# A change to a kernel

A Trainium2 kernel in raw Bass. Each change is traced through the code before it is run; then its result is given, and at the end why.

## The inputs

From the reference program:

~~~python
D_MODEL = 1024
BATCH = 1
SEQ = 512
DEPTH = 1
DEC_BATCH = 8
DEC_SEQ = 4
PAST_LEN = 256
PAGE_SIZE = 128
GDN_HEADS = 8
GDN_HEAD_DIM = 64
GDN_WIDTH = GDN_HEADS * GDN_HEAD_DIM
CONV_WIDTH = 4
CONV_DIM = 3 * GDN_WIDTH
GDN_CHUNK = 64
FOX_HEADS = 8
FOX_HEAD_DIM = 64
FOX_WIDTH = FOX_HEADS * FOX_HEAD_DIM
Q_BLOCK = 128
N_EXPERTS = 64
N_GROUPS = 8
TOPK_GROUPS = 4
TOP_K = 8
EXPERT_FF = 256
SHARED_FF = 256
ROUTED_SCALE = 2.5
DEEPNORM_ALPHA = (2.0 * DEPTH) ** 0.25
DEEPNORM_BETA = (8.0 * DEPTH) ** -0.25
LN_EPS = 1e-5
RMS_EPS = 1e-6
IN_SIZES = (CONV_DIM, GDN_WIDTH, GDN_HEADS, GDN_HEADS, FOX_WIDTH, FOX_WIDTH, FOX_WIDTH, FOX_HEADS, D_MODEL, D_MODEL)
N_IN = sum(IN_SIZES)
kernel_name = 'hybrid_gdn_fox_moe_deepnorm_adaln_step'
~~~

The reference program's inputs, by name, type and shape:

~~~text
x_prompt: float32 [1, 512, 1024]
x_sample: float32 [8, 4, 1024]
c_prompt: float32 [1, 1024]
c_sample: float32 [8, 1024]
cache_k: float32 [1, 20, 128, 8, 64]
cache_v: float32 [1, 20, 128, 8, 64]
cache_logf: float32 [1, 20, 128, 8]
state_ssm: float32 [1, 8, 8, 64, 64]
state_conv: float32 [1, 8, 3, 1536]
page_table: int32 [8, 2]
w_ada: float32 [1, 1024, 6144]
b_ada: float32 [1, 6144]
w_in: float32 [1, 1024, 5656]
conv_w: float32 [1, 4, 1536]
gdn_a_log: float32 [1, 8]
gdn_dt_bias: float32 [1, 8]
gdn_norm_g: float32 [1, 64]
fox_f_bias: float32 [1, 8]
w_branch_a: float32 [1, 512, 1024]
w_branch_b: float32 [1, 512, 1024]
w_out: float32 [1, 1024, 1024]
ln1_g: float32 [1, 1024]
ln1_b: float32 [1, 1024]
w_router: float32 [1, 1024, 64]
router_bias: float32 [1, 64]
w_gate: float32 [1, 64, 1024, 256]
w_up: float32 [1, 64, 1024, 256]
w_down: float32 [1, 64, 256, 1024]
ws_gate: float32 [1, 1024, 256]
ws_up: float32 [1, 1024, 256]
ws_down: float32 [1, 256, 1024]
ln2_g: float32 [1, 1024]
ln2_b: float32 [1, 1024]
~~~

## The kernel

This version passes the check below. Parts that the changes do not touch are left out, as marked.

~~~python
import numpy as np
import concourse.bass as bass
from concourse import mybir
F32 = mybir.dt.float32
I32 = mybir.dt.int32
U32 = mybir.dt.uint32
ALU = mybir.AluOpType
ACT = mybir.ActivationFunctionType
AX = mybir.AxisListType
P = 128
D = 1024
KD = D // P
SEQ = 512
DB, DS = 8, 4
NS_TOK = DB * DS
PT = SEQ // P
NT = PT + 1
TOK = SEQ + NS_TOK
HALF = TOK // 2
TOKS = [P] * PT + [NS_TOK]
H, HD = 8, 64
W = H * HD
CW = W // P
CONV, CT = 4, 3 * W // P
E, GRP, TOPG, TOPK = 64, 8, 4, 8
# ... lines 26 to 29 left out
SCALE = HD ** -0.5
# ... lines 31 to 33 left out
SLOT = 4096
NRING = 3
COL = dict(qkv=0, z=3 * W, b=4 * W, a=4 * W + H, q=4 * W + 2 * H, k=5 * W + 2 * H, v=6 * W + 2 * H,
           f=7 * W + 2 * H, ga=7 * W + 3 * H, gb=7 * W + 3 * H + D)
# ... lines 38 to 50 left out
for blk in range(4):
    heavy, wide, three = iter(range(2)), iter(range(3)), iter(range(3))
    for kind in ("TNXPWTWXPTWN" if blk == 0 else ("XPTWNWTXPTWN", "XPTWTWNXPTW")[blk % 2]):
# ... lines 54 to 61 left out
        elif kind == "W":
# ... lines 63 to 74 left out
class Tick:
    live = []
    def __init__(self, nc, name):
        self.sem, self.n = nc.alloc_semaphore(name), 0
        Tick.live.append(self)
    def inc(self, ins, by=1):
        ins.then_inc(self.sem, by)
        self.n += by
        return self.n
# ... lines 84 to 87 left out
def build(nc, A, O):
    Tick.live.clear()
    sb = nc.alloc_sbuf_tensor("arena", [P, 53200], F32)
    bank = [nc.alloc_psum_tensor(f"bank{i}", [P, 512], F32) for i in range(8)]
    def at(off, *dims, p=P, dt=None):
        size = int(np.prod(dims))
        v = sb[0:p, off:off + size]
        if dt is not None:
            v = v.bitcast(dt)
        if len(dims) > 1:
            names = "abcde"[:len(dims)]
            v = v.rearrange(f"p ({' '.join(names)}) -> p {' '.join(names)}",
                            **{n: d for n, d in zip(names, dims)})
        return v
# ... lines 102 to 110 left out
    T1 = NRING * SLOT
# ... lines 112 to 115 left out
    oTb = at(X0 + 11520, CW, TOK)
# ... lines 117 to 124 left out
    ident, causneg, cumU, ones = const(P), const(P), const(P), const(P)
# ... lines 126 to 138 left out
    bias24, nega, normg = const(24), const(H), const(HD)
# ... lines 140 to 145 left out
    nm, rsum, rinv = const(PT * H), const(PT * H), const(PT * H)
    p16_at = c
    lfp = const(DB * NPG, H)
    T2 = c
# ... lines 150 to 161 left out
    LATER = []
# ... lines 163 to 171 left out
    def send_until(sp, n):
        while sent[0] < min(n, len(stream)):
            i = sent[0]
            src, cols = stream[i]
            if i >= NRING:
                sp.wait_ge(*last_use[i - NRING])
            loaded[i % NRING].inc(sp.dma_start(slot[i % NRING][:, 0:KD * cols].rearrange(
                "p (k n) -> p k n", k=KD), src), 16)
# ... lines 180 to 185 left out
    def load_later(sp, j):
        src, b = LATER[j]
        later_in[b].inc(sp.dma_start(later_slot[b].rearrange("p (k n) -> p k n", k=KD), src), 16)
# ... lines 189 to 195 left out
    call = at(T1, D, p=DB + 1)
    modT = at(T1 + 1400, 2 * KD, DB + 1)
# ... lines 198 to 204 left out
    def modulate(dve, g):
        step = chained(dve, vch)
# ... lines 207 to 210 left out
        by = lambda k0: modT[:, k0 + 4 * g:k0 + 4 * g + 4, 1:DB + 1].unsqueeze(3).to_broadcast([P, 4, DB, DS])
# ... lines 212 to 219 left out
    with nc.Block() as block:
        @block.gpsimd
        def _(pool):
# ... lines 223 to 229 left out
            fill(ident, (1.0, 0.0), (eq, 0, 1, [[-1, P]]))
# ... lines 231 to 258 left out
            for cc in range(CW):
                own = n4[NS_TOK * cc:NS_TOK * cc + NS_TOK]
# ... lines 261 to 264 left out
        def _(act):
# ... lines 266 to 271 left out
            for t in range(NT):
                n = TOKS[t]
                for half in range(2):
                    act.wait_ge(xT_mm.sem, 2 * t + half + 1)
                    src = bank[4 + (2 * t + half) % 4][:, 0:4 * n].rearrange("p (k n) -> p k n", k=4)
                    xT_sb.inc(nc.scalar.copy(hT[:, 4 * half:4 * half + 4, t * P:t * P + n], src))
# ... lines 278 to 281 left out
            small.inc(act.dma_start(normg, A["gdn_norm_g"].broadcast_to([P, HD])), 16)
# ... lines 283 to 285 left out
        def _(pe):
            pe.wait_ge(cload.sem, 32)
            pe.wait_ge(const_done.sem, 1)
            for k in range(KD):
                mm = nc.tensor.transpose(bank[4][:, k * 9:k * 9 + 9], call[:, k * P:(k + 1) * P], ident[0:DB + 1, 0:DB + 1])
# ... lines 291 to 303 left out
            for t in range(NT):
                n = TOKS[t]
                for half in range(2):
# ... lines 307 to 309 left out
                    for k in range(4):
                        kk = 4 * half + k
                        mm = nc.tensor.transpose(bank[4 + j % 4][:, k * n:(k + 1) * n], x_tm[0:n, t, kk * P:(kk + 1) * P], ident[0:n, 0:n])
# ... lines 313 to 326 left out
        def _(dve):
# ... lines 328 to 337 left out
            def take_modT(i):
                dve.wait_ge(modT_mm.sem, i + 1)
                at_ = 4 * MOD_ORDER[i]
                src = bank[4 + i][:, 0:36].rearrange("p (k n) -> p k n", k=4)
                done(modT_sb, nc.vector.tensor_scalar(modT[:, at_:at_ + 4, :], src, float(at_ >= KD), None, ALU.add))
# ... lines 343 to 353 left out
    fq, fk = at(T1, CW, TOK), at(T1 + 2176, CW, TOK)
    k_tm, v_tm = at(T1 + 4352, NT, W), at(T1 + 6912, NT, W)
# ... lines 356 to 364 left out
    def feature_major(w, m, rhs, pair, kt=KD):
        for i in range(2):
            for k in range(kt):
                mm = nc.tensor.matmul(pair[i][:, 0:HALF], w[:, k, m * P:(m + 1) * P],
# ... lines 369 to 376 left out
    def token_major(out, t, lhs, w, cols, kt=KD):
# ... lines 378 to 381 left out
    def keep_warm(out, n):
        for _ in range(n):
            nc.tensor.matmul(out, ident, ident, start=True, stop=True)
    with nc.Block() as block:
        @block.tensor
        def _(pe):
# ... lines 388 to 408 left out
            def values(t):
                pe.wait_ge(fk_sb.sem, t // 2 + 1)
                fv_mm.inc(token_major(bank[t].ap(), t, hT, w, slice(0, W)) if t < PT else sample_major(bank[t], hT, w))
# ... lines 412 to 414 left out
            def key_rows(t):
                pe.wait_ge(fv_sb.sem, t + 1)
                n = TOKS[t]
                for cc in range(CW):
                    mm = nc.tensor.transpose(bank[t][0:n, cc * P:(cc + 1) * P], fk[:, cc, t * P:t * P + n], ident)
# ... lines 420 to 444 left out
            keep_warm(bank[7][:, P:2 * P], 7)
# ... lines 446 to 451 left out
        def _(act):
# ... lines 453 to 457 left out
            def take_values(t):
                act.wait_ge(fv_mm.sem, t + 1)
                for rows, cols in QUARTERS if t == PT else [(slice(0, P), slice(0, W))]:
                    ins = nc.scalar.copy(v_tm[0:TOKS[t], t, cols], bank[t][rows, 0:cols.stop - cols.start])
                    ach.inc(ins) if cols.stop < W else fv_sb.inc(ins)
# ... lines 463 to 478 left out
        def _(dve):
# ... lines 480 to 487 left out
            b24 = lambda n: bias24[0:n].unsqueeze(1)
            src = bank[7][:, 0:24 * PT].rearrange("p (t n) -> p t n", t=PT)
            step(nc.vector.tensor_tensor(sm[:, 0:PT, :], src, b24(P).to_broadcast([P, PT, 24]), ALU.add))
            gate_y.inc(nc.vector.tensor_tensor(sm[0:NS_TOK, PT, :], bank[7][0:NS_TOK, 24 * PT:24 * NT], bias24[0:NS_TOK], ALU.add))
            dve.wait_ge(gate_l.sem, 1)
            step(nc.vector.tensor_scalar(beta, spt[:, 0, :, 0:H], 1.0, None, ALU.add))
            step(nc.vector.reciprocal(beta, beta))
            gate_y.inc(nc.vector.tensor_scalar(spt[:, 1], spt[:, 1], 1.0, None, ALU.add))
            dve.wait_ge(gate_l.sem, 2)
            lf_done.inc(nc.vector.scalar_tensor_tensor(logf, sm[:, :, 16:24], 0.0, spt[:, 2, :, 16:24], ALU.min, ALU.subtract))
            step(nc.vector.scalar_tensor_tensor(gdec, sm[:, :, 8:16], 0.0, spt[:, 2, :, 8:16], ALU.max, ALU.add))
            step(nc.vector.scalar_tensor_tensor(gdec, gdec, -1.0, nega.unsqueeze(1).to_broadcast([P, NT, H]), ALU.mult, ALU.mult))
            for t in range(NT):
                dve.wait_ge(ktm_mm.sem, t + 1)
# ... lines 502 to 513 stand in the diff
    SAMP = DB * (CONV - 1 + DS)
    PRE = CONV - 1 + SEQ
    NH = DB * (CONV - 1)
    qkv_tm, z_tm = at(0, NT, 3 * W), at(T1 + 4352, NT, W)
    pre = [at(X0 + 9472 + 572 * i, PRE + SAMP) for i in range(2)]
    post, post_s = [at(X0 + 10616, SEQ), at(X0 + 4096, SEQ)], at(7680, CT, NS_TOK)
    hist, histT = at(T2 + 6096, 3 * W, p=NH + CONV), at(T1 + 11520, CT, NH + CONV)
    cnew = at(T1 + 11892, CT, CONV - 1 + NH)
    hist_load, row_zero, conv_sum, conv_act = (Tick(nc, n) for n in ("history_loaded", "rows_zeroed", "conv_summed", "conv_silu"))
    conv_e, conv_th = at(T2 + 6096, TOK), Tick(nc, "conv_tanh")
    hist_half = Tick(nc, "taps_halved")
    HALVED = len(JOBS) // 4 - 2
# ... lines 526 to 529 left out
    def open_bank(pe, group, ring):
        b = ring[taken[0] % len(ring)]
        taken[0] += 1
        n = bank_filled[b].n + 1
        if n > 1:
            pe.wait_ge(bank_read[b].sem, n - 1)
        group_at[group] = (b, n)
        return bank[b]
    def close_bank(group, mm):
        bank_filled[group_at[group][0]].inc(mm)
    def filled(eng, group):
        b, n = group_at[group]
        eng.wait_ge(bank_filled[b].sem, n)
        return bank[b]
    def read(group, ins):
        bank_read[group_at[group][0]].inc(ins)
# ... lines 546 to 550 left out
    def projection(pe, m, half, part, ring):
        g = ("in", m, half)
        if part == 0:
            open_bank(pe, g, ring)
# ... lines 555 to 561 left out
        if part:
            close_bank(g, mm)
    def gate_z(pe, t, part, ring):
        g, n = ("z", t), TOKS[t]
        if part == 0:
            open_bank(pe, g, ring)
# ... lines 568 to 570 left out
        for k in range(2 * part, 2 * part + 2):
            for rows, cols in QUARTERS if t == PT else [(slice(0, P), slice(0, W))]:
                mm = nc.tensor.matmul(out[rows, 0:cols.stop - cols.start], hT[:, k, t * P:t * P + n], w[:, k, cols],
                                      start=k == 0, stop=k == KD - 1)
        if part == 3:
            close_bank(g, mm)
    def conv_rows(pe, m, ring):
        pe.wait_ge(conv_act.sem, m + 1)
        out = open_bank(pe, ("rows", m), ring)
        for t in range(PT):
            mm = nc.tensor.transpose(out[:, t * P:(t + 1) * P], post[m % 2][:, t * P:(t + 1) * P], ident)
        close_bank(("rows", m), mm)
    def sample_rows(pe, i, ring):
        pe.wait_ge(conv_act.sem, 4 * i + 4)
        out = open_bank(pe, ("sample rows", i), ring)
        for j in range(4):
            mm = nc.tensor.transpose(out[0:NS_TOK, j * P:(j + 1) * P], post_s[:, 4 * i + j, :], ident)
        close_bank(("sample rows", i), mm)
    def conv_in(act, m, half):
        run, seqs = windows(pre[m % 2])
        src = filled(act, ("in", m, half))
        if half == 0:
            if m >= 2:
                act.wait_ge(conv_sum.sem, m - 1)
            read(("in", m, 0), nc.scalar.copy(run[:, CONV - 1:CONV - 1 + HALF], src[:, 0:HALF]))
            return
        step = chained(act, ach)
        step(nc.scalar.copy(run[:, CONV - 1 + HALF:PRE], src[:, 0:SEQ - HALF]))
        step(nc.scalar.copy(seqs[:, :, 0:CONV - 1], histT[:, m, 0:NH].rearrange("p (b i) -> p b i", b=DB)))
        read(("in", m, 1), nc.scalar.copy(seqs[:, :, CONV - 1:], src[:, SEQ - HALF:HALF].rearrange("p (b t) -> p b t", b=DB)))
# ... lines 601 to 611 left out
        step = chained(dve, vch)
# ... lines 613 to 615 left out
    def conv_part(dve, m, i):
        step = chained(dve, vch)
# ... lines 618 to 630 left out
        else:
            step(nc.vector.scalar_tensor_tensor(out, run[:, i:i + SEQ], wi, out, ALU.mult, ALU.add))
            ins = nc.vector.scalar_tensor_tensor(outs, seqs[:, :, i:i + DS], wi, outs, ALU.mult, ALU.add)
            done(conv_sum, ins) if i == CONV - 1 else step(ins)
    def take_rows(dve, m):
        src = filled(dve, ("rows", m))
        read(("rows", m), nc.vector.tensor_copy(qkv_tm[:, 0:PT, m * P:(m + 1) * P], src.ap().rearrange("p (t n) -> p t n", t=PT)))
        was_read(dve, ("rows", m))
    def load_pages(sp, b):
        for g in range(NPG):
            page = sp.value_load(A["page_table"][b:b + 1, g:g + 1], min_val=0, max_val=NPHYS - 1)
            for i, name in enumerate(("cache_k", "cache_v")):
                kv_load[b % NKV].inc(sp.dma_start(KV[b % NKV][:, NPG * i + g, :].unsqueeze(1), A[name][0, bass.ds(page, 1)].rearrange(
                    "a p h d -> p a (h d)")), 16)
    RING, SB = (5, 6), (bank[0], bank[1], bank[7])
    with nc.Block() as block:
        @block.tensor
        def _(pe):
            def scores(j):
                t, h = JOBS[j]
                if j + 1 >= len(SB):
                    pe.wait_ge(s_exp.sem, j + 1 - len(SB) + 1)
                n, low, high = P * (t + 1), slice(0, HD), slice(HD, P)
                even, odd = (SB[i % len(SB)][:, 0:n] for i in (j, j + 1))
                q, k = fq[:, h // 2, t * P:(t + 1) * P], fk[:, h // 2, 0:n]
                nc.tensor.matmul(even, q[low], k[low], start=True, stop=False)
# ... lines 657 to 670 stand in the diff
                    mm = nc.tensor.transpose(bank[2 + j % 2][:, s * P:(s + 1) * P], prob[j % 2][:, s, :], ident)
                pT_mm.inc(mm)
            scores(0)
            pe.wait_ge(hist_load.sem, 32)
            n = NH + CONV
            out = open_bank(pe, "history", RING)
            for m in range(CT):
                mm = nc.tensor.transpose(out[:, m * n:(m + 1) * n], hist[:, m * P:(m + 1) * P], ident[0:n, 0:n])
            close_bank("history", mm)
            prob_transposes(0)
            scores(2)
            for j, (t, h) in enumerate(JOBS):
                m = j // 4
                projection(pe, m, j % 4 // 2, j % 2, RING)
                if j + 1 < len(JOBS):
                    prob_transposes(j + 1)
                if j % 2 and j + 3 < len(JOBS):
# ... lines 688 to 705 stand in the diff
            hist_load.inc(sp.dma_start(hist[NH:NH + CONV, :], A["conv_w"][0]), 16)
            kp = A["k_prompt"][0, 0].rearrange("(t p) h d -> p t (h d)", p=P)
            stored.inc(sp.dma_start(kp, k_tm[:, 0:PT, :]), 16)
            stored.inc(sp.dma_start(A["k_sample"][0].rearrange("b t h d -> (b t) (h d)"), k_tm[0:NS_TOK, PT, :]), 16)
            vp = A["v_prompt"][0, 0].rearrange("(t p) h d -> p t (h d)", p=P)
            stored.inc(sp.dma_start(vp, v_tm[:, 0:PT, :]), 16)
            stored.inc(sp.dma_start(A["v_sample"][0].rearrange("b t h d -> (b t) (h d)"), v_tm[0:NS_TOK, PT, :]), 16)
            stored.inc(sp.dma_start(A["logf_prompt"][0, 0].rearrange("(t p) h -> p t h", p=P), logf[:, 0:PT, :]), 16)
            stored.inc(sp.dma_start(A["logf_sample"][0].rearrange("b t h -> (b t) h"), logf[0:NS_TOK, PT, :]), 16)
            for b in range(NKV):
                load_pages(sp, b)
            for b in range(DB):
                for g in range(NPG):
                    page = sp.value_load(A["page_table"][b:b + 1, g:g + 1], min_val=0, max_val=NPHYS - 1)
                    lf_load.inc(sp.dma_start(lfp[:, b * NPG + g, :].unsqueeze(1), A["cache_logf"][0, bass.ds(page, 1)].rearrange("a p h -> p a h")), 16)
            for m, j in ((3, 2), (7, 3)):
                filled(sp, ("in", m, 1))
                load_projection(sp, j)
# ... lines 724 to 738 stand in the diff
                diag = SB[j % len(SB)][:, t * P:(t + 1) * P]
                step(nc.vector.tensor_tensor(diag, diag, causneg, ALU.add))
# ... lines 741 to 751 stand in the diff
                if m >= 2 and j % 4 == 1:
# ... lines 753 to 764 stand in the diff
                    act.wait_ge(pT_mm.sem, j - 1)
                t = JOBS[j][0]
                n = P * (t + 1)
                s_exp.inc(nc.scalar.activation(prob[j % 2][:, 0:t + 1, :].rearrange("p s n -> p (s n)"), SB[j % len(SB)][:, 0:n], ACT.Exp,
                                               bias=nm[:, j:j + 1], accum_out=rsum[:, j:j + 1]))
            exponentials(0)
            src = filled(act, "history")
            read("history", nc.scalar.copy(histT, src[:, 0:CT * (NH + CONV)].rearrange("p (m n) -> p m n", m=CT)))
            was_read(act, "history")
            taps = histT[:, 0:HALVED, NH:NH + CONV]
            hist_half.inc(nc.scalar.mul(taps, taps, 0.5))
            for j, (t, h) in enumerate(JOBS):
                if j + 1 < len(JOBS):
# ... lines 778 to 792 stand in the diff
        @block.gpsimd
        def _(pool):
            step = chained(pool, gch)
            row_zero.inc(pool.memset(qkv_tm[:, PT, :], 0.0))
            for i in range(2):
                row_zero.inc(pool.memset(pre[i][:, 0:CONV - 1], 0.0))
            for cc in range(CW):
                for par in range(2):
                    r = slice(HD * par, HD * par + HD)
                    dst = QB[r].rearrange("p (b c t) h -> p b c t h", b=DB, c=CW)[:, :, cc, :, 2 * cc + par]
                    step(nc.gpsimd.tensor_copy(dst, fq[r, cc, SEQ:TOK].rearrange("p (b t) -> p b t", b=DB)))
# ... lines 804 to 806 left out
    kT = [at(T1 + 9472 + 1024 * i, CW, NPG * P) for i in range(2)]
# ... lines 808 to 811 left out
    group = lambda cc: slice(NS_TOK * cc, NS_TOK * cc + NS_TOK)
# ... lines 813 to 820 left out
    with nc.Block() as block:
        @block.tensor
        def _(pe):
# ... lines 824 to 834 left out
            def score(b):
# ... lines 836 to 838 left out
                for cc in range(CW):
                    for g in range(NPG):
                        at_ = 256 * (cc % 2) + P * g
                        mm = nc.tensor.transpose(bank[cc // 2][:, at_:at_ + P], KV[b % NKV][:, g, cc * P:(cc + 1) * P], ident)
# ... lines 843 to 856 left out
                q = lambda cc: QB[:, (b * CW + cc) * DS:(b * CW + cc + 1) * DS, :].rearrange("p t h -> p (t h)")
                for cc in range(CW):
                    nc.tensor.matmul(past[group(cc)], q(cc), kT[b % 2][:, cc, :], start=True, stop=False)
                for cc in range(CW):
                    nc.tensor.matmul(past[group(cc)], EH, suf[b % 2], start=False, stop=True)
                for cc in range(CW):
                    nc.tensor.matmul(new[group(cc)], q(cc), fk[:, cc, SEQ:TOK], start=True, stop=False)
                for cc in range(CW):
                    mm = nc.tensor.matmul(new[group(cc)], EH, nF[:, SEQ:TOK], start=False, stop=True)
                ss_mm.inc(mm)
                fill(b, 1)
            def value(b):
# ... lines 869 to 871 left out
                for g in range(NPG):
                    nc.tensor.transpose(bank[5][:, P * g:P * g + P], ps_[b % 2][:, P * g:P * g + P], ident)
                sp_mm.inc(nc.tensor.transpose(bank[5][0:NS_TOK, 256:384], ps_[b % 2][:, 256:288], ident))
# ... lines 875 to 877 left out
                for g in range(NPG):
                    for cc in range(CW):
                        nc.tensor.matmul(own[group(cc)], pTs[:, g, group(cc)], KV[b % NKV][:, NPG + g, cc * P:(cc + 1) * P], start=g == 0, stop=False)
                for cc in range(CW):
                    mm = nc.tensor.matmul(own[group(cc)], pTs[0:NS_TOK, 2, group(cc)], v_tm[0:NS_TOK, PT, cc * P:(cc + 1) * P], start=False, stop=True)
# ... lines 883 to 900 left out
        def _(sp):
            for b in range(NKV, DB):
                sp.wait_ge(so_mm.sem, b - NKV + 1)
                load_pages(sp, b)
                if b == DB - 1:
                    filled(sp, ("in", CT - 1, 1))
# ... lines 907 to 909 left out
        def _(act):
            def take(b):
# ... lines 912 to 914 left out
                for i in range(2):
                    ins = nc.scalar.copy(kT[b % 2][:, 2 * i:2 * i + 2, :], bank[i].ap().rearrange("p (c n) -> p c n", c=2))
                    kT_sb.inc(ins) if i else ach.inc(ins)
            def take_z(t):
                n, src = TOKS[t], filled(act, ("z", t))
                for rows, cols in QUARTERS if t == PT else [(slice(0, P), slice(0, W))]:
                    ins = nc.scalar.activation(z_tm[0:n, t, cols], src[rows, 0:cols.stop - cols.start], ACT.Silu)
                    ach.inc(ins) if cols.stop < W else read(("z", t), ins)
            for b in range(DB):
# ... lines 924 to 927 left out
                ss_exp.inc(nc.scalar.activation(ps_[b % 2], bank[2 + b % 2][:, 0:NK], ACT.Exp,
                                                bias=nm[:, b:b + 1], accum_out=rsum[:, b:b + 1]))
# ... lines 930 to 938 left out
            st_sb.inc(nc.scalar.copy(oTb[:, :, SEQ:TOK], bank[4][:, 384:512].rearrange("p (c n) -> p c n", c=CW)))
        @block.vector
        def _(dve):
            step = chained(dve, vch)
            def front(b):
# ... lines 944 to 952 left out
                step(nc.vector.reciprocal(rinv[:, b:b + 1], rsum[:, b:b + 1]))
                ss_n.inc(nc.vector.tensor_scalar(ps_[b % 2], ps_[b % 2], rinv[:, b:b + 1], None, ALU.mult))
            def back(b):
# ... lines 956 to 963 left out
                so_sb.inc(nc.vector.tensor_tensor(om.rearrange("p (r d) -> p r d", r=2), bank[5][:, 384:512].rearrange(
                    "p (r d) -> p r d", r=2), MB.unsqueeze(2).to_broadcast([P, 2, HD]), ALU.mult))
            def take_sample_rows(i):
                src = filled(dve, ("sample rows", i))
                read(("sample rows", i), nc.vector.tensor_copy(qkv_tm[0:NS_TOK, PT, 512 * i:512 * i + 512], src[0:NS_TOK, :]))
# ... lines 969 to 984 left out
    tmp1 = at(T2 + 512, 2 * W)
# ... lines 986 to 995 left out
    scr = nc.dram_tensor("sample_rows", (DB, H, DS, 3, HD), F32).ap()
    scr_ab = nc.dram_tensor("sample_gates", (DB, H, DS, 2), F32).ap()
    scr_o = nc.dram_tensor("sample_out", (DB, H, DS, HD), F32).ap()
    rows_out = Tick(nc, "sample_rows_stored")
    mod_d = nc.dram_tensor("later_modulation", (QUAD, 4 * D), F32).ap()
    cnew_rows = at(T2 + 2900, 3 * W, p=CONV - 1 + NH)
    cn_mm, cn_sb = Tick(nc, "conv_state_in_psum"), Tick(nc, "conv_state_copied")
    wba, wbb = at(2 * SLOT, CW, D), at(T1, CW, D)
# ... lines 1004 to 1006 left out
    raw, mrow = at(T1 + 11520, 512), at(7680, P)
# ... lines 1008 to 1059 left out
    def later_out(act, place):
        while fill_rd.n < ends[place]:
# ... lines 1062 to 1064 left out
            src = bank[6 + n % 2]
            if p[0] == "raw":
                if p[1]:
                    act.wait_ge(fill_mm.sem, GROUP_OF[("rows", p[1] - 1)] + 1)
                fill_rd.inc(nc.scalar.copy(raw, src.ap()))
            elif p[0] == "rows":
# ... lines 1071 to 1073 left out
                fill_rd.inc(nc.scalar.copy(mrow, src[:, 0:P]))
# ... lines 1075 to 1077 left out
            else:
# ... lines 1079 to 1082 left out
                fill_rd.inc(nc.scalar.copy(stage[j % 2][:, half * HALF:(half + 1) * HALF], src[:, 0:HALF]))
# ... lines 1084 to 1086 left out
    with nc.Block() as block:
        @block.tensor
        def _(pe):
# ... lines 1090 to 1092 left out
            for cc in range(2):
                for par in range(2):
                    nc.tensor.matmul(bank[2][64 * par:64 * par + 64, 16 * cc:16 * cc + 16], chunk1[:, 64 * cc:64 * cc + 64],
# ... lines 1096 to 1100 left out
            for m in range(CT):
                mm = nc.tensor.transpose(bank[3 + m // 4][0:n, (m % 4) * P:(m % 4 + 1) * P], cnew[:, m, :], ident)
# ... lines 1103 to 1106 left out
        def _(dve):
            step = chained(dve, vch)
            for t in range(NT):
                x = qkv_tm[:, t, 0:2 * W]
                step(nc.vector.tensor_tensor(tmp1, x, x, ALU.mult))
                step(nc.vector.tensor_reduce(ss[:, t, :], tmp1.rearrange("p (h d) -> p h d", d=HD), AX.X, ALU.add))
# ... lines 1113 to 1120 left out
            step(nc.vector.reciprocal(ss, ss))
            step(nc.vector.tensor_scalar(ss[:, :, 0:H], ss[:, :, 0:H], HD ** -0.5, None, ALU.mult))
            for t in reversed(range(NT)):
                x = qkv_tm[:, t, 0:2 * W].rearrange("p (h d) -> p h d", d=HD)
                step(nc.vector.tensor_tensor(x, x, ss[:, t, :].unsqueeze(2).to_broadcast([P, 2 * H, HD]), ALU.mult))
        @block.scalar
        def _(act):
            step = chained(act, ach)
            step(nc.scalar.copy(ab[:, :, 0], beta[0:NS_TOK, PT, :]))
# ... lines 1130 to 1132 left out
            for i in range(3):
                cn_sb.inc(nc.scalar.copy(cnew_rows[:, 512 * i:512 * i + 512], bank[3 + i][0:n, :]))
            later_out(act, "squares")
            act.wait_ge(g_sb.sem, 1)
            step(nc.scalar.copy(nF_odd[:, 0:SEQ], bank[1][0:H, :]))
# ... lines 1138 to 1157 left out
    rows_of = [at(T1 + 6912, 4, W), at(T1 + 9472, 4, W)]
    kd_of = [at(T2, W), at(T1 + 8960, W)]
# ... lines 1160 to 1167 left out
    S = at(T2 + 6656, CW, HD)
    u = at(T2 + 6912, W)
    sS, stmp = at(T1, HD, 32), at(T1 + 2048, HD, 32)
    sx = at(X0 + 13696, DS, 3, HD)
# ... lines 1172 to 1184 left out
    S_kept, ro = at(T1 + 4096, CW, HD), at(T1 + 12216, NT, H)
# ... lines 1186 to 1189 left out
    KK_BANK = (2, 3, 4, 5)
    with nc.Block() as block:
        @block.tensor
        def _(pe):
            col = lambda h: slice((h % 4) * P, (h % 4 + 1) * P)
            part_of = lambda h: slice(HD * (h % 2), HD * (h % 2) + HD)
            half_of = lambda h: slice(HD * (h // 2), HD * (h // 2) + HD)
            def keys_and_decays(t):
                rows4 = rows_of[t % 2]
                pe.wait_ge(r_done.sem, 3 * t + 2)
                srcs = [qkv_tm[:, t, W:2 * W], rows4[:, 0], qkv_tm[:, t, 0:W], rows4[:, 1]]
                for i, s in enumerate(srcs):
                    if t and i == 2:
                        pe.wait_ge(u_sb.sem, 4 * t)
                    for cc in range(CW):
                        mm = nc.tensor.transpose(bank[i][:, cc * P:(cc + 1) * P], s[:, cc * P:(cc + 1) * P], ident)
# ... lines 1206 to 1208 left out
                for i in range(H):
                    h, half = (i // 2, slice(0, HD)) if i % 2 == 0 else (4 + i // 2, slice(HD, P))
# ... lines 1211 to 1219 left out
            def levels(t):
# ... lines 1221 to 1224 left out
                for hb in range(2):
                    for h in range(4 * hb, 4 * hb + 4):
                        mm = nc.tensor.transpose(bank[hb][:, col(h)], Um[:, h, :], ident)
                    t_mm.inc(mm)
                for l in range(NL):
# ... lines 1230 to 1241 left out
                    if l == 0:
                        later_pieces(pe, (t, "level"), 1)
                        for hb in range(2):
                            pe.wait_ge(u_sb.sem, k + hb + 1)
                            for h in range(4 * hb, 4 * hb + 4):
                                mm = nc.tensor.transpose(bank[hb][:, col(h)], Um[:, h, :], ident)
                            t_mm.inc(mm)
            def weighted_rows(t):
# ... lines 1250 to 1253 left out
                for h in range(H):
                    nc.tensor.matmul(bank[4][:, HD * h:HD * h + HD], Um[:, h, :], rows4[:, 3, HD * h:HD * h + HD], start=True, stop=True)
                for h in range(H):
                    mm = nc.tensor.matmul(bank[5][part_of(h), (h // 2) * P:(h // 2 + 1) * P], rows4[:, 2, HD * h:HD * h + HD], Um[:, h, :],
# ... lines 1258 to 1262 left out
            def states(t, ch):
# ... lines 1264 to 1273 left out
                for h in range(H):
                    c64, r = slice(HD * h, HD * h + HD), part_of(h)
                    nc.tensor.matmul(bank[1 + 3 * (h % 2)][k, half_of(h)], gqT[r, h // 2, k], S[r, h // 2, :], start=True, stop=True)
                    nc.tensor.matmul(bank[5][k, c64], dec[k, h, k], u[k, c64], start=True, stop=True)
                    mm = nc.tensor.matmul(bank[0][r, (h // 2) * HD:(h // 2 + 1) * HD], kd[k, c64], u[k, c64], start=True, stop=True)
# ... lines 1279 to 1290 left out
            keep_warm(bank[2][:, 384:512], 9)
        @block.vector
        def _(dve):
            step = chained(dve, vch)
            hd = lambda v: v.rearrange("p (h d) -> p h d", h=H)
            wide = lambda v: v.unsqueeze(2).to_broadcast([P, H, HD])
            def scaled_rows(t, i):
                q, k, v = (hd(qkv_tm[:, t, W * j:W * j + W]) for j in range(3))
# ... lines 1299 to 1305 left out
                ins = nc.vector.tensor_tensor(hd(out), x, wide(by[:, t, :] if t == 0 else by_psum[:, in_psum]), ALU.mult)
                step(ins) if i in (2, 3) else done(r_done, ins)
            def keys_and_decays(t):
                dec = dec_of[t % 2]
                dve.wait_ge(kk_mm.sem, t + 1)
                for i in range(2):
                    d4 = bank[i].ap().rearrange("p (h n) -> p h n", h=4)
                    done(dec_sub, nc.vector.tensor_tensor(d4, d4, decneg.unsqueeze(1).to_broadcast([P, 4, P]), ALU.add))
                dve.wait_ge(dec_exp.sem, t + 1)
                for i in range(4):
                    pair = bank[KK_BANK[i]].ap().rearrange("p (h w n) -> p h w n", h=2, w=2)
                    first = 4 * (i % 2) + i // 2
                    hs = slice(first, first + 3, 2)
                    step(nc.vector.tensor_tensor(LT[:, hs, :], pair[:, :, 0, :], dec[:, hs, :], ALU.mult))
                    ins = nc.vector.tensor_tensor(dec[:, hs, :], pair[:, :, 1, :], dec[:, hs, :], ALU.mult)
                    done(lt_done, ins) if i == 3 else step(ins)
            def block_inverses(t):
                dve.wait_ge(xp_made.sem, t + 1)
                dve.wait_ge(n16_in.sem, 32 * (t + 1))
                for j in range(15):
                    n = 15 - j
                    row = xp[:, :, j:j + 1].to_broadcast([P, 8, n])
                    step(nc.vector.tensor_tensor(p16[:, :, 0:n], row, n16[:, j:j + 1, j + 1:16].to_broadcast([P, 8, n]), ALU.mult))
# ... lines 1329 to 1336 left out
            def states(t, ch):
# ... lines 1338 to 1343 left out
                step(nc.vector.tensor_tensor(S_kept, S, glast[:, ch, t, :].unsqueeze(2).to_broadcast([P, CW, HD]), ALU.mult))
# ... lines 1345 to 1358 left out
            for t in range(PT):
                q = hd(qkv_tm[:, t, 0:W])
# ... lines 1361 to 1380 left out
                done(o_sb, nc.vector.tensor_tensor(qkv_tm[:, t, 0:W], qkv_tm[:, t, 0:W], bank[5].ap(), ALU.add))
                if t < PT - 1:
                    step(nc.vector.tensor_tensor(u, qkv_tm[:, t, 0:W], qkv_tm[:, t, 0:W], ALU.mult))
                    step(nc.vector.tensor_reduce(ro[:, t, :], hd(u), AX.X, ALU.add))
        @block.scalar
        def _(act):
            def keys_and_decays(t):
# ... lines 1388 to 1391 left out
                for i in range(4):
                    dst = gqT_of[t % 2] if i == 3 else trT[:, i]
                    tr_sb.inc(nc.scalar.copy(dst, bank[i].ap().rearrange("p (c n) -> p c n", c=CW)))
# ... lines 1395 to 1405 left out
                xp_made.inc(nc.scalar.copy(xp, i16))
                for b in range(4):
                    rows, cols = slice(32 * b, 32 * b + 16), slice(32 * b + 16, 32 * b + 32)
                    ach.inc(nc.scalar.copy(Lm_of[0][rows, :, cols], LT[rows, :, cols]))
                for b in range(2):
                    rows, cols = slice(64 * b, 64 * b + 32), slice(64 * b + 32, 64 * b + 64)
                    ins = nc.scalar.copy(Lm_of[1][rows, :, cols], LT[rows, :, cols])
# ... lines 1413 to 1416 left out
            def scales_to_psum(t):
                ach.inc(nc.scalar.copy(by_psum[:, 0:2], gs[:, 1:3, t, :]))
                by_in.inc(nc.scalar.copy(by_psum[:, 2], beta[:, t, :]))
            def take_T(t, l):
                k = 2 * (NL * t + l)
                for hb in range(2):
                    act.wait_ge(t_mm.sem, k + hb + 1)
                    t_sb.inc(nc.scalar.copy(Tm[:, 4 * hb:4 * hb + 4, :], bank[hb].ap().rearrange("p (h n) -> p h n", h=4)))
            def take_P1(t, l):
                k = 2 * (NL * t + l)
                for hb in range(2):
                    act.wait_ge(p1_mm.sem, k + hb + 1)
                    p1_sb.inc(nc.scalar.copy(P1[:, 4 * hb:4 * hb + 4, :], bank[hb].ap().rearrange("p (h n) -> p h n", h=4)))
# ... lines 1430 to 1451 left out
        def _(sp):
            for b in range(DB):
                for i in range(3):
                    rows_out.inc(sp.dma_start(scr[b, :, :, i].rearrange("h t d -> t h d"),
                                              qkv_tm[DS * b:DS * b + DS, PT, W * i:W * i + W].rearrange("p (h d) -> p h d", h=H)), 16)
# ... lines 1457 to 1510 left out
        def _(pool):
# ... lines 1512 to 1518 left out
            for t in range(NT):
                z = z_tm[:, t, :].rearrange("p (h d) -> p h d", h=H)
                step(nc.gpsimd.tensor_tensor(z, z, normg.unsqueeze(1).to_broadcast([P, H, HD]), ALU.mult))
# ... lines 1522 to 1526 left out
            over_v = lambda x: x.unsqueeze(2).to_broadcast([P, HD, 32])
            by_v = stmp.rearrange("p k v -> p v k")
            TT, TS = nc.gpsimd.tensor_tensor, nc.gpsimd.tensor_scalar
            def sum_keys(out):
                n = HD // 2
                while n >= 1:
                    dst = stmp[:, 0:n, :] if n > 1 else out.unsqueeze(1)
                    step(TT(dst, stmp[:, 0:n, :], stmp[:, n:2 * n, :], ALU.add))
                    n //= 2
            for t in range(DS):
# ... lines 1537 to 1542 left out
                step(TT(stmp, over_v(kt), skv.unsqueeze(1).to_broadcast([P, HD, 32]), ALU.mult))
# ... lines 1544 to 1554 left out
            for b in range(DB):
                so_back.inc(pool.dma_start(qkv_tm[DS * b:DS * b + DS, PT, 0:W].rearrange("p (h d) -> p h d", h=H),
# ... lines 1557 to 1559 left out
    wo = at(T1 + 6912, KD, 512), at(0, KD, 512)
# ... lines 1561 to 1563 left out
    sqt = at(T2 + 512, W)
    on = [at(T2 + 1700 + 512 * i, W) for i in range(2)]
    ro_sum, ro_root, on_done, onT_mm, onT_sb = (Tick(nc, n) for n in (
        "out_squares_summed", "out_norms_rooted", "gated_out_done", "gated_outT_in_psum", "gated_outT_copied"))
    with nc.Block() as block:
        @block.vector
        def _(dve):
# ... lines 1571 to 1573 left out
            for t in (PT - 1, PT):
                x = qkv_tm[:, t, 0:W]
                step(nc.vector.tensor_tensor(sqt, x, x, ALU.mult))
                step(nc.vector.tensor_reduce(ro[:, t, :], hd(sqt), AX.X, ALU.add))
            done(ro_sum, nc.vector.tensor_scalar(ro, ro, 1.0 / HD, RMS_EPS, ALU.mult, ALU.add))
            dve.wait_ge(ro_root.sem, 1)
            step(nc.vector.reciprocal(ro, ro))
            for t in range(NT):
# ... lines 1582 to 1584 left out
                step(nc.vector.tensor_tensor(hd(o), hd(qkv_tm[:, t, 0:W]), ro[:, t, :].unsqueeze(2).to_broadcast([P, H, HD]), ALU.mult))
                done(on_done, nc.vector.tensor_tensor(o, o, z_tm[:, t, :], ALU.mult))
        @block.tensor
        def _(pe):
            for t in range(NT):
                n = TOKS[t]
                if t == 0:
                    pe.wait_ge(branch_in[1].sem, 16)
                    yb_mm.inc(feature_major(wbb, 0, oTb, bank[4:6], CW))
# ... lines 1594 to 1649 left out
    y_d = nc.dram_tensor("expert_rows", (TOK * TOPK, D), F32).ap()
# ... lines 1651 to 1658 left out
        cols = slice(D * i, D * i + D)
# ... lines 1660 to 1776 left out
    def load_expert(sp, n, e, gu, dn):
        both = gate_up_slot(n)
        for name, dst, tick in (("w_gate", both[:, 0], gu), ("w_up", both[:, 1], gu), ("w_down", down_slot(n), dn)):
# ... lines 1780 to 1783 left out
            src = A[name][0, bass.ds(e, 1)].rearrange("a r n -> (a r) n")
            sp.dma_start(dst, src.rearrange("(p k) n -> p k n", p=P)).then_inc(tick.sem, 16)
# ... lines 1786 to 1877 left out
    with nc.Block() as block:
        @block.sync
        def _(sp):
# ... lines 1881 to 1909 left out
            for t in TAIL:
                n = TOKS[t]
                if t == PT:
                    src = y_d[SEQ * TOPK:TOK * TOPK, :].rearrange("(i q c) d -> q i (c d)", q=4, c=2)
# ... lines 1914 to 1916 left out
                src = y_d[P * t * TOPK:(P * t + n) * TOPK, :].rearrange("(p k) d -> p k d", k=TOPK)
# ... lines 1918 to 2156 left out
        def _(act):
# ... lines 2158 to 2168 left out
            def take_h2T(t):
                n = TOKS[t]
                for half in range(2):
                    act.wait_ge(h2T_mm.sem, 2 * t + half + 1)
                    src = bank[2 + half][:, 0:4 * n].rearrange("p (k n) -> p k n", k=4)
# ... lines 2174 to 2185 left out
            def shared_hiddenT(t):
# ... lines 2187 to 2190 left out
                src = bank[6 if t < 3 else 7]
# ... lines 2192 to 2215 left out
            def xT_low(u):
# ... lines 2217 to 2219 left out
                nc.scalar.copy(XT[u % 2][:, 0:4, :], bank[0].ap().rearrange("p (k n) -> p k n", k=4)).then_inc(xt_a.sem, 1)
# ... lines 2221 to 2225 left out
            def y_low(u):
# ... lines 2227 to 2229 left out
                nc.scalar.copy(Yb[u % RY][:, 0:512], bank[5][:, :]).then_inc(y_a.sem, 1)
# ... lines 2231 to 2246 left out
            def late(i):
                act.wait_ge(ov_xt.sem, i + 1)
                nc.scalar.copy(XT[0][:, 0:4, :], bank[0].ap().rearrange("p (k n) -> p k n", k=4)).then_inc(ov_xa.sem, 1)
# ... lines 2250 to 2252 left out
                nc.scalar.copy(Yb[0][:, 0:512], bank[5][:, :]).then_inc(ov_ya.sem, 1)
# ... lines 2254 to 2641 left out
~~~

## The check

Each version is built for the chip and then run in the instruction-level simulator with its race detector on. The run must end, and the outputs must be finite and agree with the reference within bounds. A version can fail by a data race, a semaphore race, a deadlock, NaN or inf, wrong values, a read of memory that it has not written, or a refusal by the build. The simulator fills memory that was never written with NaN and refuses most reads of bytes that still belong to an earlier tile.

## Change 1, to the kernel above

~~~diff
--- before.py
+++ after.py
@@ -502,12 +502,11 @@
                 n = TOKS[t]
                 ktm_sb.inc(nc.vector.tensor_copy(k_tm[0:n, t, :], bank[t][0:n, :]))
     prob = [at(T1 + 9472 + 512 * i, PT, P) for i in range(2)]
-    probT = [at(T1 + 10496 + 512 * i, PT, P) for i in range(2)]
-    o_rows = at(T2 + 1400, W)
+    probT = [at(a, PT, P) for a in (T1 + 10496, T1 + 11008, T2 + 1400)]
     KV = [at(a, 2 * NPG, W) for a in (T2 + 2000, T2 + 4048, X0 + 13696)]
     s_mm, s_max, s_exp = Tick(nc, "scores_product"), Tick(nc, "scores_max"), Tick(nc, "probs_done")
     pT_mm, pT_sb, pv_mm = Tick(nc, "probsT_in_psum"), Tick(nc, "probsT_copied"), Tick(nc, "values_product")
-    o_norm, oT_mm, oT_sb = Tick(nc, "o_normalised"), Tick(nc, "oT_in_psum"), Tick(nc, "oT_copied")
+    p_norm, oT_sb = Tick(nc, "probs_normalised"), Tick(nc, "oT_copied")
     NKV = len(KV)
     kv_load = [Tick(nc, f"pages_loaded{i}") for i in range(NKV)]
     JOBS = [(t, h) for t in range(PT) for h in range(H)]
@@ -657,14 +656,8 @@
                 nc.tensor.matmul(odd, E8_all[high, h + 1, :], nF_all[high, 0:n], start=True, stop=False)
                 s_mm.inc(nc.tensor.matmul(even, E8_all[low, h, :], nF_all[low, 0:n], start=False, stop=True))
                 s_mm.inc(nc.tensor.matmul(odd, q[high], k[high], start=False, stop=True))
-            def out_transposes(t):
-                pe.wait_ge(o_norm.sem, t + 1)
-                out = open_bank(pe, ("oT", t), RING)
-                for cc in range(CW):
-                    mm = nc.tensor.transpose(out[:, cc * P:(cc + 1) * P], o_rows[:, cc * P:(cc + 1) * P], ident)
-                close_bank(("oT", t), mm)
             def prob_transposes(j):
-                pe.wait_ge(s_exp.sem, j + 1)
+                pe.wait_ge(p_norm.sem, j + 1)
                 if j >= 2:
                     pe.wait_ge(pT_sb.sem, j - 1)
                 for s in range(JOBS[j][0] + 1):
@@ -688,18 +681,19 @@
                     scores(j + 3)
                 if j % 4 == 2 and m >= 2:
                     conv_rows(pe, m - 2, RING)
+                if j % 2 == 0:
+                    continue
                 pe.wait_ge(pT_sb.sem, j + 1)
-                if t and h == 0:
-                    pe.wait_ge(o_norm.sem, t)
+                if t and h == 1:
+                    pe.wait_ge(oT_sb.sem, t)
+                pair = slice(P * (h // 2), P * (h // 2) + P)
                 for s in range(t + 1):
-                    mm = nc.tensor.matmul(bank[4][:, h * HD:(h + 1) * HD], probT[j % 2][:, s, :],
-                                          v_tm[:, s, h * HD:(h + 1) * HD], start=s == 0, stop=s == t)
+                    for i in (j - 1, j):
+                        head, half = JOBS[i][1], slice(HD * (i % 2), HD * (i % 2) + HD)
+                        mm = nc.tensor.matmul(bank[4][half, pair], v_tm[:, s, head * HD:(head + 1) * HD], probT[i % 3][:, s, :],
+                                              start=s == 0, stop=s == t)
                 pv_mm.inc(mm)
-                if t and h == 3:
-                    out_transposes(t - 1)
             keep_warm(bank[0][:, 0:P], 4)
-            out_transposes(PT - 1)
-            keep_warm(bank[0][:, 0:P], 6)
         @block.sync
         def _(sp):
             hist_load.inc(sp.dma_start(hist[0:NH, :], A["state_conv"][0].rearrange("b i c -> (b i) c")), 16)
@@ -724,15 +718,11 @@
         @block.vector
         def _(dve):
             step = chained(dve, vch)
-            def normalise(t):
-                dve.wait_ge(pv_mm.sem, H * (t + 1))
-                if t:
-                    filled(dve, ("oT", t - 1))
-                cols = slice(H * t, H * t + H)
-                step(nc.vector.reciprocal(rinv[:, cols], rsum[:, cols]))
-                src = bank[4].ap().rearrange("p (h d) -> p h d", h=H)
-                o_norm.inc(nc.vector.tensor_tensor(o_rows.rearrange("p (h d) -> p h d", h=H), src,
-                                                   rinv[:, cols].unsqueeze(2).to_broadcast([P, H, HD]), ALU.mult))
+            def normalise(j):
+                probs = prob[j % 2][:, 0:JOBS[j][0] + 1, :]
+                dve.wait_ge(s_exp.sem, j + 1)
+                step(nc.vector.reciprocal(rinv[:, j:j + 1], rsum[:, j:j + 1]))
+                p_norm.inc(nc.vector.tensor_scalar(probs, probs, rinv[:, j:j + 1], None, ALU.mult))
             def maxima(j):
                 t = JOBS[j][0]
                 dve.wait_ge(s_mm.sem, j + 1)
@@ -741,11 +731,9 @@
                 s_max.inc(nc.vector.tensor_reduce(nm[:, j:j + 1], SB[j % len(SB)][:, 0:P * (t + 1)], AX.X, ALU.max, negate=True))
             CONV_AT = {5: (0,), 6: (1, 2), 7: (3,)}
             for j, (t, h) in enumerate(JOBS):
-                if t == 0 or h != 1:
-                    maxima(j)
-                if t and h == 0:
-                    maxima(j + 1)
-                    normalise(t - 1)
+                maxima(j)
+                if j:
+                    normalise(j - 1)
                 m = j // 4
                 for i in CONV_AT.get(j, ()) if j < 8 else (j % 4,):
                     conv_part(dve, m - 1, i)
@@ -753,12 +741,12 @@
                     conv_gate(dve, m - 2)
                 if m >= 2 and j % 4 == 3:
                     take_rows(dve, m - 2)
-            normalise(PT - 1)
+            normalise(len(JOBS) - 1)
         @block.scalar
         def _(act):
             def take_oT(t):
-                src = filled(act, ("oT", t))
-                read(("oT", t), nc.scalar.copy(oTb[:, :, t * P:(t + 1) * P], src.ap().rearrange("p (c n) -> p c n", c=CW)))
+                act.wait_ge(pv_mm.sem, CW * (t + 1))
+                oT_sb.inc(nc.scalar.copy(oTb[:, :, t * P:(t + 1) * P], bank[4].ap().rearrange("p (c n) -> p c n", c=CW)))
             def exponentials(j):
                 act.wait_ge(s_max.sem, j + 1)
                 if j >= 2:
@@ -778,15 +766,15 @@
                     exponentials(j + 1)
                 n = P * (t + 1)
                 act.wait_ge(pT_mm.sem, j + 1)
-                if j >= 2:
-                    act.wait_ge(pv_mm.sem, j - 1)
-                pT_sb.inc(nc.scalar.copy(probT[j % 2][:, 0:t + 1, :].rearrange("p s n -> p (s n)"), bank[2 + j % 2][:, 0:n]))
+                if j >= 3:
+                    act.wait_ge(pv_mm.sem, (j - 3) // 2 + 1)
+                pT_sb.inc(nc.scalar.copy(probT[j % 3][:, 0:t + 1, :].rearrange("p s n -> p (s n)"), bank[2 + j % 2][:, 0:n]))
                 m = j // 4
                 if j % 2:
                     conv_in(act, m, j % 4 // 2)
                 if j % 4 == 0 and m >= 2:
                     conv_tanh(act, m - 2)
-                if t and h == 4:
+                if t and h == 0:
                     take_oT(t - 1)
             take_oT(PT - 1)
             conv_silu(act, HALVED)
~~~

### Trace

**Step 1. The diff, in order.**
- Buffers: `probT` grows from two to three slots of PT*P = 512 words at T1+10496, T1+11008 and T2+1400. `o_rows`, at T2+1400, goes.
- Ticks: `o_norm` and `oT_mm` go, `p_norm` arrives, `oT_sb` stays.
- PE: `out_transposes` goes; `prob_transposes(j)` waits on `p_norm` instead of `s_exp`.
- PE loop: the values product runs only at odd j, for the pair (j-1, j), with `v_tm` stationary and `probT[i % 3]` moving, into `bank[4][half, pair]`. It waits for `oT_sb` at h == 1. The out-transposes and one `keep_warm` at the end go.
- DVE: `normalise(j)` scales `prob[j % 2]` in place.
- DVE loop: `maxima(j)`, then `normalise(j - 1)`, every trip; `normalise(31)` after the loop.
- ACT: `take_oT(t)` copies `bank[4]` to `oTb`, after `pv_mm` reaches CW*(t+1).
- ACT loop: three-slot `probT` with a `pv_mm` wait from j = 3; `take_oT(t-1)` moves from h == 4 to h == 0.

**Step 2. Third `probT` slot.** T2+1400 plus 512 ends at T2+1912; `KV[0]` starts at T2+2000. The slot has exactly the extent of the removed `o_rows`. Slots written: job 0 to 0, 1 to 1, 2 to 2, 3 to 0. At j = 3 ACT waits `(3-3)//2+1` = 1, the pair (0,1), so job 0 has been read. At j = 4 it waits 1, covering job 1. At j = 5 it waits 2, the pair (2,3), covering job 2. At j = 31 it waits 15, the pair (28,29), covering job 28. Each reuse is guarded.

**Step 3. Values product: shape and PSUM.** Stationary `v_tm[:, s, 64 columns]` is K = 128, M = 64; moving `probT[i % 3][:, s, :]` is N = 128; the output is 64 x 128, which `bank[4][half, pair]` is. For j = 3 the heads are 2 and 3, halves 0:64 and 64:128, columns 128:256, which is head order in `oTb`'s chunk 1.

Do two open accumulation groups in one bank clear each other's bits? The Trainium skill's PSUM page says `first_mm` clears the bank on the 32-partition quadrants written, and that groups in different quadrants are independent. Even heads write quadrants 0-1 and odd heads 2-3, so interleaving them over s is sound. A later pair's start clears bits of finished columns, not their data.

**Step 4. `bank[4]` between PE and ACT.** `take_oT(0)` at ACT j = 8 waits `pv_mm` >= 4, met after PE j = 7. PE at j = 9 (t = 1, h = 1) waits `oT_sb` >= 1 before writing `bank[4]`. At j = 8 PE writes nothing there, because of `continue`. Tile 3 is copied by `take_oT(3)` at `pv_mm` >= 16, the last pair. No overlap and no cycle here.

**Step 5. In-place scaling of `prob`.** `normalise(j)` waits `s_exp` >= j+1, the reciprocal goes through `step`, and then `p_norm` rises. Both operands are in SBUF, and a [P,1] scalar is legal for VectorE. ACT rewrites `prob[j % 2]` only after `pT_mm` >= j-1, and those transposes waited for `p_norm`. So writer, scaler, reader and next writer are in a chain.

**Step 6. Can the first trips advance with the new dependency?** PE trip j calls `prob_transposes(j + 1)`, needing `p_norm` >= j+2. DVE trip k leaves `p_norm` at k. So PE trip j cannot pass its transposes until DVE trip j+2 has run `normalise(j+1)`.
- PE before the loop: `prob_transposes(0)` needs `p_norm` 1, from DVE trip 1. `maxima(1)` there needs `s_mm` 2, which `scores(0)` gives.
- PE trip 0 needs `p_norm` 2, from DVE trip 2. `maxima(2)` needs `s_mm` 3, from `scores(2)`, already issued.
- PE trip 1 needs 3, from DVE trip 3. `maxima(3)` needs `s_mm` 4, also from `scores(2)`.
- PE trip 2 needs 4, from DVE trip 4. `maxima(4)` uses `scores(4)`, issued in PE trip 1.

The scores run far enough ahead. The question becomes whether DVE, inside trip j+1, waits for anything that PE produces in trip j after its transposes.

**Step 7. DVE waits inside a trip.** Convolution input first: `conv_part(1, 0)` at DVE trip 8 uses `conv_in(act, 1, 1)` from ACT trip 7, which uses the projection closed at the head of PE trip 7. Reaching that needs PE trip 6 past `prob_transposes(7)`, `p_norm` >= 8, and `normalise(7)` stands earlier in DVE trip 8. That closes.

Next, `take_rows`: DVE runs `if m >= 2 and j % 4 == 3:` `take_rows(dve, m - 2)`. First at j = 11, m = 2, it runs `src = filled(dve, ("rows", 0))`, a plain `eng.wait_ge(bank_filled[b].sem, n)`.

That bank is filled by `conv_rows(pe, 0, RING)`, under `if j % 4 == 2 and m >= 2`, so in PE trip 10. In that trip the order is `projection`, then `prob_transposes(11)`, then (j even, no scores) `conv_rows(pe, 0, RING)`.

`prob_transposes(11)` begins `pe.wait_ge(p_norm.sem, 12)`. The twelfth `p_norm` increment is `normalise(11)`, called by DVE in trip 12, after `take_rows(dve, 0)` of trip 11.

So DVE trip 11 waits for `conv_rows(0)`, which stands behind PE's wait for `p_norm` 12, which stands behind DVE trip 11. At that moment `p_norm` is 11.

**Step 8. Can anything break the cycle?** `p_norm` is incremented only in `normalise`, once per job. The rows bank count n is reached only by `close_bank(("rows", 0), mm)`, since `bank_filled` rises by one per group and only PE closes groups in the printed code; an earlier fill of the same bank gives at most n-1. The Trainium skill's PSUM page calls VectorE's queue strict FIFO, and PE's reordering is of weight loads only, as the TensorE page says. A queue's wait therefore holds what follows.

In the old version the wait was `s_exp` >= 12, satisfied by `exponentials(11)` in ACT trip 10, fed by `maxima(11)`, which precedes `take_rows` in DVE trip 11. The extra hop through a DVE trip later is what closes the loop.

**Step 9. Remaining places.** `conv_rows` itself needs `conv_act`, whose producing lines are partly left out; the cycle does not depend on them. Any unseen use of `o_norm` or `oT_mm` cannot be judged. No unordered access appears in trips 0 to 10.

**Step 10. Weighing.** One fault is found and it holds on every schedule: PE in trip 10 and DVE in trip 11 wait on each other, and ACT then stalls at `pT_mm` >= 12. The product, slots and normalisation are otherwise consistent. The forecast is that the run stops in a deadlock before any output is compared.

Verdict before the run: it deadlocks (chance of passing: 3 in 100).

### Result

The version deadlocked.

~~~text
DeadlockException: Deadlock detected!
simulate(): machine quiescent with 6 timeline(s) still parked — deadlock:
  Core 0: PE waits for DVE, DVE waits for PE.
  The program has branches, so an instruction said to be still to come may never run.
  Core 0: PE is stuck at I-1028 (EventSemaphore, just before kernel.py:664): probs_normalised (Sem148) is 11 and must be >= 12. DVE I-1983 (TensorScalarPtr, kernel.py:725) would add 1, but comes 5 instructions after I-1974, where DVE is stuck; 20 more instructions would add to it.
  Core 0: DVE is stuck at I-1974 (TensorCopy, kernel.py:636): filled_bank6 (Sem160) is 3 and must be >= 4. PE I-1036 (Matmult, kernel.py:580) would add 1, but comes 7 instructions after I-1028, where PE is stuck; 18 more instructions would add to it.
  Core 0: PL is stuck at I-2625 (EventSemaphore, just after kernel.py:793): barrier_Pool_Activation_PE_DVE_SP_gather (Sem96) is 0 and must be >= 4. SP I-2622 (Drain, just before kernel.py:640) would add 1, but comes 3 instructions after I-1825, where SP is stuck; 31 more instructions would add to it.
  Core 0: ACT is stuck at I-2385 (EventSemaphore, just before kernel.py:756): scores_max (Sem143) is 12 and must be >= 13. DVE I-1979 (TensorReduce, kernel.py:731) would add 1, but comes 3 instructions after I-1974, where DVE is stuck; 19 more instructions would add to it.
  Core 0: SP is stuck at I-1825 (DMACopy, kernel.py:185): filled_bank6 (Sem160) is 3 and must be >= 5. PE I-1036 (Matmult, kernel.py:580) would add 1, but comes 7 instructions after I-1028, where PE is stuck; 18 more instructions would add to it.
~~~

## Trying a fix

Step 7 found it: PE's stuck wait is probs_normalised 11 against 12 in `prob_transposes(11)`; DVE's is filled_bank6 3 against 4 in `take_rows(dve, 0)`. Repair: `conv_rows` must precede `prob_transposes(j + 1)`; moving it mends every `j % 4 == 2` trip and keeps DVE's order.

~~~diff
--- before.py
+++ after.py
@@ -676,10 +676,10 @@
                 m = j // 4
                 projection(pe, m, j % 4 // 2, j % 2, RING)
+                if j % 4 == 2 and m >= 2:
+                    conv_rows(pe, m - 2, RING)
                 if j + 1 < len(JOBS):
                     prob_transposes(j + 1)
                 if j % 2 and j + 3 < len(JOBS):
                     scores(j + 3)
-                if j % 4 == 2 and m >= 2:
-                    conv_rows(pe, m - 2, RING)
                 if j % 2 == 0:
                     continue
~~~

DVE trip 11 now gets its rows bank before PE asks for `p_norm` 12. The moved wait needs `conv_act`, likely raised around DVE trip 9, and the ring bank's read by `conv_in` in ACT trip 9; neither needs `prob_transposes(11)`. Bank order is unchanged. The remaining risk is a fault the deadlock hid: left-out uses of the third `probT` slot's words, or the new product's values. A pass is likely. Chance of passing: 85 in 100.

The patched version passed the check.

The patched version passed, so the order `conv_rows` before `prob_transposes(j + 1)` cures the cycle in the simulator; it was not run on a chip. The product, the third `probT` slot and the in-place scaling stay. Given up: in the trips that call `conv_rows`, the transposes of job `j + 1` now stand behind its waits for `conv_act` and for the ring bank. The place of `conv_act` near DVE trip 9 was a guess at left-out lines.

## Why change 1 failed

The deciding rule is program order on each queue plus the printed semaphores: the Trainium skill's PSUM page calls VectorE strict FIFO, and its TensorE page reorders only weight loads, so a chip would hang likewise (not run). Before the change, `exponentials(11)` needed only `maxima(11)`, ahead of `take_rows` in its DVE trip, and the transposes of job 9, issued in PE trip 8.

The trace in hindsight. Step 7 decided it, and the passing run bears it out: only the place of `conv_rows` in the PE trip was altered.

Step 10 is false in "ACT then stalls at `pT_mm` >= 12". In trip 11 ACT first meets `exponentials(12)`, which waits for `s_max` 13, and `maxima(12)` lies in DVE trip 12. The message shows that wait. Step 1's "every trip" is loose: under `if j:` trip 0 runs no `normalise`, as step 6 counts it.

Step 9 set the unseen `conv_act` lines aside, and the message agrees: PE had not reached the `conv_act` wait of trip 10.

To carry over. When a wait on one engine is moved to a tick produced by another engine's loop, find the trip that gives the needed count and check that neither the instruction that gives it nor an earlier one on that producer waits, directly or through other engines, for work queued behind the moved wait.
